# A change to a kernel

A Trainium2 kernel in Tile. Each change is traced through the code before it is run; then its result is given, and at the end why.

## The inputs

From the reference program:

~~~python
D_MODEL = 1024
BATCH = 1
SEQ = 512
DEPTH = 2
D_MIX = D_MODEL
HG_HEADS = 4
HG_DK = 64
HG_DV = 64
HG_QK = HG_HEADS * HG_DK
HG_W = HG_HEADS * HG_DV
GD_HEADS = 4
GD_DK = 128
GD_DV = 128
GD_QK = GD_HEADS * GD_DK
GD_W = GD_HEADS * GD_DV
RG_W = D_MIX - HG_W - GD_W
RG_BLOCKS = 4
RG_BD = RG_W // RG_BLOCKS
RG_C = 8.0
CONV_W = 4
D_FF = 2816
CHUNK = 64
EPS = 1e-6
SPLIT_SIZES = (HG_QK, HG_QK, HG_W, HG_W, GD_QK, GD_QK, GD_W, GD_W, GD_HEADS, GD_HEADS, RG_W, RG_W)
SPLIT_POINTS = tuple(int(p) for p in np.cumsum(SPLIT_SIZES)[:-1])
N_IN = int(sum(SPLIT_SIZES))
kernel_name = 'hybrid_hgrn2_gdn_rglru_macaron'
~~~

The reference program's inputs, by name, type and shape:

~~~text
x: float32 [1, 512, 1024]
norm_ffn1: float32 [2, 1024]
ffn1_gate: float32 [2, 1024, 2816]
ffn1_up: float32 [2, 1024, 2816]
ffn1_down: float32 [2, 2816, 1024]
norm_mix: float32 [2, 1024]
w_in: float32 [2, 1024, 3592]
hg_lb: float32 [2, 256]
hg_norm_w: float32 [2, 64]
gd_conv_w: float32 [2, 4, 1536]
gd_a_log: float32 [2, 4]
gd_dt_bias: float32 [2, 4]
gd_norm_w: float32 [2, 128]
rg_conv_w: float32 [2, 4, 256]
rg_conv_b: float32 [2, 256]
rg_wr: float32 [2, 4, 64, 64]
rg_br: float32 [2, 256]
rg_wi: float32 [2, 4, 64, 64]
rg_bi: float32 [2, 256]
rg_lambda: float32 [2, 256]
w_out: float32 [2, 1024, 1024]
norm_ffn2: float32 [2, 1024]
ffn2_gate: float32 [2, 1024, 2816]
ffn2_up: float32 [2, 1024, 2816]
ffn2_down: float32 [2, 2816, 1024]
norm_final: float32 [1024]
~~~

## The kernel

This version passes the check below. Parts that the changes do not touch are left out, as marked.

~~~python
import numpy as np
import concourse.bass as bass
from concourse import mybir
F32 = mybir.dt.float32
F32R = mybir.dt.float32r
I32 = mybir.dt.int32
AF = mybir.ActivationFunctionType
ALU = mybir.AluOpType
AX = mybir.AxisListType
PSUM = bass.MemoryType.PSUM
P = 128
L = 2
D = 1024
S = 512
KT = D // P
FF = 2816
FT = FF // P
NJ = S // P
THIRDS = ((0, 8), (8, 8), (16, 6))
N_GUD = [n for _, n in THIRDS]
EPS = 1e-6
NV = 264
LEVELS = (1, 2, 4, 8, 16, 32, 64)
MASKED = LEVELS[:5]
C_N1, C_NM, C_N2 = 0, 8, 16
C_CW = 24
C_RCW = C_CW + 48
C_RCB = C_RCW + 8
C_BR = C_RCB + 2
C_BI = C_BR + 2
C_LAM = C_BI + 2
C_LB = C_LAM + 2
C_HGW = C_LB + 2
C_GDW = C_HGW + 1
C_AL = C_GDW + 1
C_DT = C_AL + 4
NPC = C_DT + 4
NPAR = L * NPC + 8
K_ID = 0
K_GT = 128
K_ONE = 256
K_LE = 384
K_I16 = 512
K_I32 = 768
K_HALF = K_I32 + 128
K_LV = K_HALF + 2
NCST = K_LV + 64 * len(MASKED)
def bc(ap, n):
    return ap[:, :, None].to_broadcast([ap.shape[0], ap.shape[1], n])
class Slots:
    def __init__(self):
        self.now, self.at, self.sides = 0, {}, []
    def fire(self, event):
        self.at[event] = self.now
    def due(self, w):
        event, n = w
        return event in self.at and self.now >= self.at[event] + n
    def add(self, line):
        self.sides.append([(None, 0), line])
        self.at.setdefault(None, 0)
    def step(self):
        for side in list(self.sides):
            if self.due(side[0]):
                try:
                    w = next(side[1])
                    if not isinstance(w, tuple):
                        key = id(side)
                        self.at[key] = self.now
                        w = (key, w)
                    side[0] = w
                except StopIteration:
                    self.sides.remove(side)
        self.now += 1
    def run(self, main):
        main = list(main)
        idle = 0
        while main or self.sides:
            for i, (need, line) in enumerate(main):
                if need is None or self.due(need):
                    del main[i]
                    for _ in line:
                        self.step()
                    idle = 0
                    break
            else:
                self.step()
                idle += 1
                assert idle < 100, (main, self.sides, self.at)
class Trunk:
    def __init__(self, tc, t):
        self.tc, self.nc, self.t = tc, tc.nc, t
        self.n = 0
        self.Y = [None] * KT
    def nm(self, s):
        self.n += 1
        return f"{s}_{self.n}"
    def tile(self, pool, shape, dt, tag, bufs=None):
        kw = {} if bufs is None else {"bufs": bufs}
        return pool.tile(list(shape), dt, tag=tag, name=self.nm(tag), **kw)
    def bank(self, tag="mm", shape=(P, S)):
        if tag == "hx":
            return self.pair()[:, 0, 0:shape[1]]
        return self.tile(self.pp, shape, F32, tag, 3)
    def pair(self):
        return self.tile(self.pp, (P, 2, S), F32, "hx", 1)
    def tmp(self, shape=(P, S), tag="tmp", dt=F32):
        return self.tile(self.tp, shape, dt, tag)
    def small(self, n, tag="sm", dt=F32):
        return self.tile(self.sp, (P, n), dt, tag)
# ... lines 110 to 133 left out
    def _load(self):
        src, n = self.units[len(self.loaded)]
        raw = self.tile(self.wp, (P, NWU), F32, "wraw", 3)
        self.nc.sync.dma_start(out=raw[:, 0:n], in_=src)
        self.loaded.append((raw, n))
    def begin(self):
        nc, x = self.nc, self.t["x"]
        z = self.tile(self.np_, (P, S), F32, "sq")
        nc.vector.memset(z[:, 0:S // 2], 0.0)
        ps = self.bank("mx")
# ... lines 144 to 146 left out
        raws = [self.tile(self.wp, (P, NWU), F32, "wraw", 3) for _ in range(2)]
        def load(i, h, e=nc.sync):
            c = slice(h * half, (h + 1) * half)
            e.dma_start(out=raws[i][:, c], in_=self.units[i][0][:, c])
        def take(k, n=1):
            nc.sync.dma_start(out=self.x[:, k:k + n, :], in_=x[:, k:k + n, :])
# ... lines 153 to 173 left out
    def _split(self, j=None):
# ... lines 175 to 177 left out
        if i >= 2 * (len(self.units) - LAST):
            hi, lo = [self.tile(self.fp, (P, n // 2), F32R, f"{t}{i}") for t in ("khi", "klo")]
        else:
            hi = self.tile(self.wp, (P, NWU // 2), F32R, "whi")
            lo = self.tile(self.wp, (P, NWU // 2), F32R, "wlo")
# ... lines 183 to 189 left out
    def weights(self):
        i = self.used
        while len(self.loaded) < min(len(self.units), i + 1 + self.AHEAD_L):
            self._load()
        while len(self.ready) < min(2 * len(self.units), 2 * i + 2 + self.AHEAD_S):
            self._split()
        self.used += 1
        return self.ready[2 * i:2 * i + 2]
    AHEAD_L = 2
    AHEAD_S = 2
    def behind(self, ins, last):
        if last is not None:
            info = mybir.DependencyInfo(mybir.DependencyClass.NoSync, mybir.DependencyReason.DATA)
            self.tc.add_manual_dep(ins.ins, last.ins.name, info, reason="one group at a time in a bank")
    def mm3(self, ps, w, x, order):
        for n, k in enumerate(order):
            self.mm3_step(ps, w, x, n, len(order), k)
    def mm3_step(self, ps, w, x, n, size, k):
        nc = self.nc
        half = size // 2
        i = n - half * (n // half)
        a, b = [t[:, i * P:(i + 1) * P] for t in w[n // half]]
        xh, xl = x[k]
        nc.tensor.matmul(ps, lhsT=a, rhs=xh, start=(n == 0), stop=False)
        nc.tensor.matmul(ps, lhsT=a, rhs=xl, start=False, stop=False)
        nc.tensor.matmul(ps, lhsT=b, rhs=xh, start=False, stop=(n == size - 1))
    def spare(self, i):
        return self.tile(self.ap_, (P, 4, S), F32, f"y{i}")
    def second(self, parts=(0, 1, 2, 3)):
        for i in parts:
            y = self.tile(self.ap_, (P, 4, S), F32R, f"y{i}")
            if i in (0, 3):
                for j in range(2):
                    self.Y[(0 if i == 0 else 6) + j] = (y[:, j, :], y[:, 2 + j, :])
            else:
                for j in range(4):
                    o = self.Y[2 + j] or (None, None)
                    self.Y[2 + j] = (y[:, j, :], o[1]) if i == 1 else (o[0], y[:, j, :])
    def parts(self, k, v):
        yh, yl = self.Y[k]
        self.nc.scalar.copy(yh, v)
        self.nc.vector.tensor_tensor(yl, v, yh.bitcast(F32), ALU.subtract)
# ... lines 232 to 251 left out
    def norm_begin(self):
        self.ssq = self.tile(self.np_, (P, S), F32, "ssq")
    def norm_add(self, k, c=slice(0, S)):
        nc = self.nc
        if k == 0:
            nc.scalar.activation(self.ssq, self.x[:, 0, :], AF.Square)
        else:
            sq = self.tile(self.np_, (P, S), F32, "sq")[:, c]
            nc.scalar.activation(sq, self.x[:, k, c], AF.Square)
            nc.vector.tensor_tensor(self.ssq[:, c], self.ssq[:, c], sq, ALU.add)
    def scaled(self, k, col):
        nc = self.nc
        w = self.par[:, col + k:col + k + 1]
        xh, xl = self.xh[:, k, :], self.xl[:, k, :]
        nc.scalar.activation(xh, self.x[:, k, :], AF.Copy, scale=w)
        nc.vector.scalar_tensor_tensor(xl, self.x[:, k, :], w, xh.bitcast(F32), ALU.mult, ALU.subtract)
    def norm_end(self, j0=0, n=NJ):
        rt = self.rstd(j0, n)
        return (rt,) + self.spread(rt, n)
    def rstd(self, j0, n, tag="hx"):
        nc = self.nc
        ps = self.bank(tag, (P, n))
        for j in range(n):
            nc.tensor.matmul(ps[:, j:j + 1], lhsT=self.ssq[:, (j0 + j) * P:(j0 + j + 1) * P],
                             rhs=self.one[:, 0:1], start=True, stop=True)
        rt = self.tile(self.np_, (P, NJ), F32, "rt", 2)[:, 0:n]
        self.rsqrt(rt, ps, n, 1.0 / D, EPS)
        return rt
    def spread(self, rt, n, tag="hx"):
# ... lines 281 to 289 left out
        rb = self.tile(self.np_, (P, S), F32, "rb")[:, 0:n * P]
        nc.scalar.copy(rb, pb)
        return pb, rb
    def ffn(self, l, f, nxt):
        nc = self.nc
        rt, _, rb = self.norm_end()
        X = [(self.xh[:, k, :], self.xl[:, k, :]) for k in range(KT)]
# ... lines 297 to 346 left out
    def last_down(self, ws):
        nc = self.nc
        n = THIRDS[2][1]
        H = S // 2
        k0 = KT - LAST
        xw = self.tile(self.fp, (P, KT, S), F32, "xw")
# ... lines 353 to 359 left out
        def down(h, i):
            k, c = k0 + i, cs[h]
            pd = self.bank("mm", (P, H))
            for m in range(n):
                self.mm3_step(pd, ws[i], [(a[:, c], b[:, c]) for a, b in self.Y[0:n]], m, n, m)
                if m == n // 2 - 1:
                    yield
            xm = self.x[:, k, c]
            nc.vector.scalar_tensor_tensor(xm, pd, 0.5, xm, ALU.mult, ALU.add)
            self.norm_add(k, c)
            nc.scalar.activation(xw[:, k, c], xm, AF.Copy, scale=w[:, k:k + 1])
            yield
        def by_tokens(k):
            for j in range(2):
                nc.tensor.transpose(tok[j][k // 4][:, (k % 4) * P:(k % 4 + 1) * P],
                                    xw[:, k, H + j * P:H + (j + 1) * P], self.ident)
        with self.tc.manual_schedule(engines={mybir.EngineType.PE}):
# ... lines 377 to 401 left out
        for i in range(4):
            j, a = i % 2, i // 2
            o = self.tile(self.fp, (P, S), F32, f"ot{i}")
# ... lines 405 to 431 left out
    def lower_bounds(self):
# ... lines 433 to 437 left out
        for l in range(L):
            d = self.small(2, f"lb_e{l}")
            nc.vector.tensor_tensor(d, a[l], mx, ALU.subtract)
            nc.scalar.activation(d, d, AF.Exp)
            e.append(d)
        s = self.small(2, "lb_s")
        nc.vector.tensor_tensor(s, e[0], e[1], ALU.add)
# ... lines 445 to 447 left out
        self.lb = self.tile(self.cp, (P, 2 * L), F32, "lb")
        self.olb = self.tile(self.cp, (P, 2 * L), F32, "olb")
# ... lines 450 to 454 left out
    def rg_rates(self):
        nc = self.nc
        v = self.small(2 * L, "rr_v")
        for l in range(L):
            c = l * NPC + C_LAM
            nc.vector.tensor_scalar(v[:, 2 * l:2 * l + 2], self.par[:, c:c + 2], -1.0, None, ALU.mult)
        y = self.small(2 * L, "rr_y")
        self.log1pexp(y, v, 2 * L)
        self.rate = self.tile(self.cp, (P, 2 * L), F32, "rate")
        nc.vector.tensor_scalar(self.rate, y, -8.0, None, ALU.mult)
    def neg_rates(self):
        nc = self.nc
        self.nea = self.tile(self.cp, (P, 4 * L), F32, "nea")
        for l in range(L):
            c = l * NPC + C_AL
            nc.scalar.activation(self.nea[:, 4 * l:4 * l + 4], self.par[:, c:c + 4], AF.Exp)
        nc.vector.tensor_scalar(self.nea, self.nea, -1.0, None, ALU.mult)
    def project(self, then, event=None):
        ps = self.bank()
        w = self.weights()
        for k in range(KT):
            self.mm3_step(ps, w, self.X, k, KT, k)
            if k % 2 and k < KT - 1:
                yield
        then(ps)
        if event is not None:
            self.sl.fire(event)
        yield
    def conv(self, ps, w, bias=None):
        nc = self.nc
        pad = self.tmp((P, S + 4))
        nc.gpsimd.memset(pad[:, 0:4], 0.0)
        nc.vector.tensor_tensor(pad[:, 4:], ps, self.rb, ALU.mult)
        c = self.tmp()
        if bias is None:
            nc.scalar.activation(c, pad[:, 4:], AF.Copy, scale=w[3])
        else:
            nc.scalar.activation(c, pad[:, 4:], AF.Identity, scale=w[3], bias=bias)
        for i in range(3):
            nc.vector.scalar_tensor_tensor(c, pad[:, 1 + i:1 + i + S], w[i], c, ALU.mult, ALU.add)
        return c
    def silu(self, out, v):
        self.nc.scalar.activation(out, v, AF.Silu)
    def out_parts(self, k, v0, v1, w):
        nc = self.nc
        y = self.tmp()
        if w is None:
            nc.vector.tensor_tensor(y, v0, v1, ALU.mult)
        else:
            nc.vector.scalar_tensor_tensor(y, v0, w, v1, ALU.mult, ALU.mult)
        self.parts(k, y)
    def mixer(self, l, nxt):
        nc = self.nc
        with self.tc.manual_schedule(engines={mybir.EngineType.PE}):
            self.mixer_in(l)
            self.mixer_out(l, nxt)
    def mixer_in(self, l):
        nc = self.nc
        self.X = [(self.xh[:, k, :], self.xl[:, k, :]) for k in range(KT)]
        self.sl = sl = Slots()
        HV = self.tile(self.mp, (P, NJ, 256), F32, "hg_v")
        ba = self.tile(self.mp, (P, NJ, 8), F32, "ba")
        pv = self.pair()
        pv = [self.bank("mx", (P, NV)) for _ in range(2)] + [pv[:, j, 0:NV] for j in range(2)]
        for q in range(4):
            w = self.weights()
            if q == 2:
                self.rt = self.rstd(0, NJ, "mx")
            for j in range(NJ):
                for kk in range(2):
                    k = 2 * q + kk
                    xh = self.xh[:, k, j * P:(j + 1) * P]
                    xl = self.xl[:, k, j * P:(j + 1) * P]
                    a, b = w[kk]
                    nc.tensor.matmul(pv[j], lhsT=xh, rhs=a, start=(k == 0), stop=False)
                    nc.tensor.matmul(pv[j], lhsT=xh, rhs=b, start=False, stop=False)
                    nc.tensor.matmul(pv[j], lhsT=xl, rhs=a, start=False, stop=(k == KT - 1))
        _, self.rb = self.spread(self.rt, NJ, "mm")
        for j in range(NJ):
            nc.vector.tensor_scalar(ba[:, j, :], pv[j][:, 256:264], self.rt[:, j:j + 1], None, ALU.mult)
        for j in range(NJ):
            nc.scalar.activation(HV[:, j, :], pv[j][:, 0:256], AF.Copy, scale=self.rt[:, j:j + 1])
        for line in (self.gdn_gates(l, ba), self.gdn_k(), self.gdn_q(), self.gdn_v(), self.gdn_core(),
                     self.hgrn(1, HV), self.hgrn(0, HV), self.hgrn_norm(HV), self.rglru(l), self.hgrn_out(l, HV),
                     self.gdn_out(l)):
            sl.add(line)
        main = []
        for i in range(28):
            if i in KIND:
                kind, n, need = KIND[i]
                main.append((MIX_ORDER.index(i), need, getattr(self, "in_" + kind)(l, n)))
        main.sort(key=lambda m: m[0])
        self.first = []
        main = [(need and (need, 0), line) for _, need, line in main]
        main += [(("y", 0), self.out_first()) for _ in range(2)]
        sl.run(main)
    def out_first(self):
        ps, w = self.bank(), self.weights()
        for n in range(KT // 2):
            self.mm3_step(ps, w, self.Y, n, KT, Y_ORDER[n])
            if n % 2:
                yield
        self.first.append((ps, w))
    def mixer_out(self, l, nxt):
        nc = self.nc
        self.norm_begin()
        for m in range(KT):
            if m < len(self.first):
                ps, w = self.first[m]
                for n in range(KT // 2, KT):
                    self.mm3_step(ps, w, self.Y, n, KT, Y_ORDER[n])
            else:
                ps = self.bank()
                self.mm3(ps, self.weights(), self.Y, Y_ORDER)
            xm = self.x[:, m, :]
            nc.vector.tensor_tensor(xm, ps, xm, ALU.add)
            self.norm_add(m)
            self.scaled(m, nxt)
    def in_gd(self, l, m):
        c0 = l * NPC + C_CW + 4 * m
        def then(ps):
            if m == 0:
                self.Q = self.tile(self.mp, (P, 4, S), F32, "r_q")
            if m == 4:
                self.kt = self.spare(3)
            if m < 4:
                out = self.Q[:, m, :]
            elif m < 8:
                out = self.kt[:, m - 4, :]
            else:
                out = self.vt[m] = self.tmp()
            c = self.conv(ps, [self.par[:, c0 + i:c0 + i + 1] for i in range(4)])
            self.silu(out, c)
        self.vt = getattr(self, "vt", {})
        return self.project(then, f"gd{m}")
    def gdn_gates(self, l, ba):
        nc = self.nc
        sl = self.sl
        c0 = l * NPC
        v3 = lambda t: t.rearrange("p (c h) -> p c h", h=4)
        self.beta = self.tile(self.mp, (P, 16), F32, "beta")
        y = self.small(16, "g_y")
        dt = self.par[:, c0 + C_DT:c0 + C_DT + 4][:, None, :].to_broadcast([P, NJ, 4])
        nc.vector.tensor_tensor(v3(y), ba[:, :, 4:8], dt, ALU.add)
        sp = self.small(16, "g_sp")
        self.log1pexp(sp, y, 16)
        self.g = self.tile(self.mp, (P, 16), F32, "g")
        nea = self.nea[:, 4 * l:4 * l + 4][:, None, :].to_broadcast([P, NJ, 4])
        nc.vector.tensor_tensor(v3(self.g), v3(sp), nea, ALU.mult)
        gh = [self.small(16, f"g_{t}", F32R) for t in "hl"]
        nc.vector.tensor_copy(gh[0], self.g)
        nc.vector.tensor_tensor(gh[1], self.g, gh[0].bitcast(F32), ALU.subtract)
        low = self.tile(self.mp, (P, 4, S), F32R, "r_q")
        gm = []
        for c in range(NJ):
            gm.append([self.tile(self.mp, (P, 4, P), F32R, "gt", 4).rearrange("p a b -> p (a b)"), low[:, c, :]])
            for t, o in zip(gh, gm[c]):
                nc.vector.tensor_tensor(o.rearrange("p (a b) -> p a b", b=P),
                                        self.le[:, None, :].to_broadcast([P, 4, P]),
                                        bc(t[:, 4 * c:4 * c + 4].bitcast(F32), P), ALU.mult)
        yield 12
        ps = self.bank("mx", (P, 3, 16))
        for i, lhs in enumerate((self.le, self.gt, self.one)):
            nc.tensor.matmul(ps[:, i, :], lhsT=lhs, rhs=self.g, start=True, stop=True)
        self.ex = self.tile(self.mp, (P, 3, 16), F32, "gex")
        nc.scalar.activation(self.ex, ps, AF.Exp)
        self.nex = self.tile(self.mp, (P, 16), F32, "gnex")
        nc.vector.tensor_scalar(self.nex, self.ex[:, 0, :], -1.0, None, ALU.mult)
        self.DT = self.tile(self.mp, (P, 16, P), F32, "DT")
        pr = self.pair()
        pd = [pr[:, 0:1, :], pr[:, 1:2, :], self.bank("mx")[:, None, :], self.bank("mx")[:, None, :]]
        for c in range(NJ):
            for i in range(2):
                nc.tensor.matmul(pd[c][:, 0, :], lhsT=self.gt_r, rhs=gm[c][i], start=(i == 0), stop=(i == 1))
        for c, p in ((0, pr), (2, pd[2]), (3, pd[3])):
            n = p.shape[1]
            dt = self.DT[:, 4 * c:4 * (c + n), :]
            nc.scalar.activation(dt.rearrange("p a b -> p (a b)"), p.rearrange("p a b -> p (a b)"), AF.Exp)
            nc.vector.tensor_tensor(dt, dt, self.le[:, None, :].to_broadcast([P, 4 * n, P]), ALU.mult)
        nc.scalar.activation(v3(self.beta), ba[:, :, 0:4], AF.Sigmoid)
        sl.fire("DT")
    def gdn_tok(self, v):
        ps = self.bank("mx", (P, NJ, P))
        for c in range(NJ):
            self.nc.tensor.transpose(ps[:, c, :], v[:, c * P:(c + 1) * P], self.ident)
        return ps
    def gdn_squares(self, ps, out):
        junk = self.gtmp()
        for c in range(NJ):
            self.nc.scalar.activation(junk[:, c, :], ps[:, c, :], AF.Square, accum_out=out[:, c:c + 1])
    def gtmp(self, shape=(P, 4, P)):
        return self.tile(self.mp, shape, F32, "gt", 4)
    def gdn_k(self):
        nc = self.nc
        sl = self.sl
        self.LT = self.spare(0).rearrange("p a (b c) -> p (a b) c", b=4)
        self.Kn = self.tile(self.mp, (P, 4 * (NJ - 1), P), F32, "Kn")
        ksq = self.tile(self.mp, (P, 4, NJ), F32, "ksq")
        hc = lambda t: t.rearrange("p (c h) d -> p h c d", h=4)
        def low(h):
            k = self.kt[:, h, :]
            ps = self.bank("mx", (P, NJ, P))
            for c in range(NJ):
                kc = k[:, c * P:(c + 1) * P]
                nc.tensor.matmul(ps[:, c, :], lhsT=kc, rhs=kc, start=True, stop=True)
            nc.vector.tensor_tensor(hc(self.LT)[:, h], ps, hc(self.DT)[:, h], ALU.mult)
        for h in range(4):
            yield (f"gd{4 + h}", GAP)
            ps = self.gdn_tok(self.kt[:, h, :])
            self.gdn_squares(ps, ksq[:, h, :])
            yield ("DT", 1)
            for c in range(NJ - 1):
                nc.scalar.activation(self.Kn[:, 4 * c + h, :], ps[:, c, :], AF.Copy,
                                     scale=self.ex[:, 1, 4 * c + h:4 * c + h + 1])
            low(h)
        ch = lambda t: t.rearrange("p (c h) -> p h c", h=4)
        rk = self.small(16, "rk")
        self.rsqrt(rk, ksq.rearrange("p h c -> p (h c)"), 16, 1.0, EPS)
        rk = rk.rearrange("p (h c) -> p h c", h=4)
        self.bk = self.tile(self.mp, (P, 16), F32, "bk")
# ... lines 675 to 679 left out
        self.ik = self.tile(self.mp, (P, 4, NJ), F32, "ik")
# ... lines 681 to 683 left out
    def gdn_q(self):
        nc = self.nc
        qsq = self.tile(self.mp, (P, 4, NJ), F32, "qsq")
# ... lines 687 to 689 left out
        self.qe = self.tile(self.mp, (P, 16), F32, "qe")
# ... lines 691 to 701 left out
    def gdn_v(self):
        nc = self.nc
        for h in range(4):
            yield (f"gd{8 + h}", GAP)
            if h == 0:
                self.V = self.tile(self.mp, (P, 16, P), F32, "gd_v")
            ps = self.gdn_tok(self.vt[8 + h])
            for c in range(NJ):
                nc.scalar.activation(self.V[:, 4 * c + h, :], ps[:, c, :], AF.Copy, scale=self.ik[:, h, c:c + 1])
        self.sl.fire("V")
    def gdn_solve(self):
        nc = self.nc
        LT = self.LT
        G = self.gtmp((P, 16, 16))
        dl, di = [self.tile(self.dp, (8, 16, 16, 16), F32, t) for t in ("dl", "di")]
# ... lines 717 to 722 left out
        for j in range(15):
            n = 15 - j
            t = self.tile(self.sp, (P, 16, 16), F32, "solve", 1)
# ... lines 726 to 740 left out
    def transposed(self, x, t):
        flat = lambda v: v.rearrange("p q t -> p (q t)")
        self.nc.vector.transpose(flat(x), flat(t))
# ... lines 744 to 751 left out
        py = self.bank("mx", (P, 16, 16))
# ... lines 753 to 756 left out
        nc.scalar.activation(y, py, AF.Copy, scale=self.half[1])
# ... lines 758 to 769 left out
        py = self.bank("mx", (P, 16, 32))
# ... lines 771 to 807 left out
    def gdn_core(self):
# ... lines 809 to 813 left out
        X = self.X_
        st = None
        osq = self.tile(self.mp, (P, 16), F32, "osq")
        for c in range(NJ):
# ... lines 818 to 845 left out
            if c < NJ - 1:
# ... lines 847 to 850 left out
                s2 = self.tile(self.mp, (P, 4, P), F32, "state", bufs=2)
                if st is None:
                    nc.vector.tensor_copy(s2, ps)
                else:
# ... lines 855 to 859 left out
            for h in range(4):
                nc.tensor.matmul(p1[:, h, :], lhsT=self.DT[:, 4 * c + h, :], rhs=vn[:, h, :], start=True, stop=True)
            if st is None:
                nc.scalar.copy(o, p1)
            else:
# ... lines 865 to 869 left out
            if c == NJ - 2:
                self.sl.fire("states")
            yield 2
        self.sl.fire("chain")
        nc.vector.tensor_tensor(osq, osq, self.qe, ALU.add)
        ro = self.tile(self.mp, (P, 16), F32, "ro")
        self.rsqrt(ro, osq, 16, 1.0 / P, 0.0)
        for c in range(NJ):
            cs = slice(4 * c, 4 * c + 4)
            o = self.Q[:, :, c * P:(c + 1) * P]
            nc.vector.tensor_tensor(o, o, bc(ro[:, cs], P), ALU.mult)
        self.sl.fire("o")
    def in_z(self, l, h):
        def then(ps):
            z = self.Kn[:, 4 * h:4 * h + 4, :] if h < NJ - 1 else self.DT[:, 0:4, :]
            self.z[h] = z = z.rearrange("p a b -> p (a b)")
            self.nc.vector.tensor_tensor(z, ps, self.rb, ALU.mult)
            self.silu(z, z)
        self.z = getattr(self, "z", {})
        return self.project(then, f"z{h}")
    def gdn_out(self, l):
        c0 = l * NPC
        yield ("o", 0)
        yield ("rg", 0)
        self.second((1, 2))
        yield 4
        for h in range(4):
            yield (f"z{h}", 3)
            ps = self.bank("mx", (P, 4, P))
            for c in range(NJ):
                self.nc.tensor.transpose(ps[:, c, :], self.Q[:, h, c * P:(c + 1) * P], self.ident)
            self.out_parts(2 + h, ps.rearrange("p a b -> p (a b)"), self.z[h],
                           self.par[:, c0 + C_GDW:c0 + C_GDW + 1])
    def in_hf(self, l, i):
        nc = self.nc
        def then(ps):
            if i == 0:
                f, qk, sd = [self.tile(self.mp, (P, n), F32, t) for n, t in ((S, "hg_f"), (2 * S, "hg_qk"), (2 * S, "hg_sd"))]
            else:
                v = self.tile(self.mp, (P, 4 * S), F32, "gd_v")
                f, qk, sd = self.tile(self.mp, (P, S), F32, "hg1f"), v[:, 0:2 * S], v[:, 2 * S:]
            self.hg[i] = d = dict(f=f, qk=qk, q=qk[:, 0:S], k=qk[:, S:], sd=sd, tot=f)
            d["sc"] = self.tile(self.mp, (P, S // 2), F32, "hg_sc", bufs=2)
            nc.vector.memset(sd.rearrange("p (g t) -> p g t", t=P)[:, :, 0:96], 0.0)
            d["kk"] = f[:, 0:(NJ - 1) * P].rearrange("p (j c) -> p j c", c=P)
            d["st"] = self.tile(self.mp, (P, NJ - 1, P), F32, f"hg_st{i}")
            f, k = d["f"], d["k"]
            nc.vector.tensor_tensor(f, ps, self.rb, ALU.mult)
            nc.scalar.activation(f, f, AF.Sigmoid)
            o = 2 * l + i
            nc.vector.tensor_scalar(f, f, self.olb[:, o:o + 1], self.lb[:, o:o + 1], ALU.mult, ALU.add)
            nc.vector.tensor_scalar(k, f, -1.0, 1.0, ALU.mult, ALU.add)
        self.hg = getattr(self, "hg", {})
        return self.project(then)
    def in_hq(self, l, i):
        def then(ps):
            q = self.hg[i]["q"]
            self.nc.vector.tensor_tensor(q, ps, self.rb, ALU.mult)
            self.silu(q, q)
        return self.project(then, f"hq{i}")
    def hgrn_level(self, i, H):
        nc = self.nc
        d = self.hg[i]
        q, k, sd = d["q"], d["k"], d["sd"]
        if H == 1:
            nc.vector.tensor_tensor(q, q, d["f"], ALU.mult)
        elif H > 1:
            nb, h = S // H, H // 2
            tv = d["tot"].rearrange("p (b two) -> p two b", two=2)
            qk = d["qk"][:, h:2 * S - h].rearrange("p (x m h) -> p x m h", x=2, h=h)[:, :, 0:2 * nb - 1:2, :]
            nc.vector.tensor_tensor(qk, qk, tv[:, :, :, None].to_broadcast([P, 2, nb, h]), ALU.mult)
            j = H.bit_length() % 2
            t2 = self.tile(self.mp, (P, (S // 4, S // 2)[j < 1]), F32, f"hg_t{j}{i}")[:, 0:nb]
            nc.vector.tensor_tensor(t2, tv[:, 0], tv[:, 1], ALU.mult)
            d["tot"] = t2
        if H == P:
            return
        ps = self.pair()
        st = sd.rearrange("p (g t) -> p g t", t=P)
        if H <= 16:
            n = 16 if H else 32
            half = lambda v: v.rearrange("p (b two h) -> p b two h", two=2, h=H)[:, :, 1, :] if H else v
            for j in range(NJ):
                for o in range(0, P, 32):
                    c = slice(j * P + o, j * P + o + 32)
                    for e in range(2):
                        r = slice(64 * e, 64 * e + 64)
                        out = ps[o:o + 32, e, j * n:(j + 1) * n]
                        if H:
                            out = out.rearrange("p (b h) -> p b h", h=H)
                        nc.tensor.matmul(out, lhsT=k[r, c], rhs=half(q[r, c]), start=True, stop=True)
            if H == 0:
                nc.vector.tensor_tensor(d["sc"].rearrange("p (e t) -> p e t", e=2), ps[:, :, 0:NJ * n],
                                        self.i32[:, None, :].to_broadcast([P, 2, NJ * n]), ALU.mult)
                return
            m = NJ * n // H
            lv = self.lvl[:, MASKED.index(H), :].bitcast(I32).rearrange("p (m h) -> p m h", h=H)
            nc.vector.copy_predicated(
                d["sc"].rearrange("p (e m two h) -> p e m two h", e=2, two=2, h=H)[:, :, :, 1, :],
                lv[:, None].to_broadcast([P, 2, m, H]), ps[:, :, 0:NJ * n].rearrange("p e (m h) -> p e m h", h=H))
            if H == 16:
                sc = d["sc"].rearrange("p (g t) -> p g t", t=32)
                for o in range(0, P, 32):
                    nc.scalar.copy(st[o:o + 32, :, o:o + 32], sc[o:o + 32])
            return
        pt = ps.rearrange("p e (j t) -> p (e j) t", t=P)
        for j in range(NJ):
            for o in range(0, P, 2 * H):
                a, b = slice(o, o + H), slice(o + H, o + 2 * H)
                for e in range(2):
                    r = slice(64 * e, 64 * e + 64)
                    nc.tensor.matmul(pt[a, NJ * e + j, b], lhsT=k[r, j * P + a.start:j * P + a.stop],
                                     rhs=q[r, j * P + b.start:j * P + b.stop], start=True, stop=True)
        for o in range(0, P, 2 * H):
            nc.scalar.copy(st[o:o + H, :, o + H:o + 2 * H], pt[o:o + H, :, o + H:o + 2 * H])
# ... lines 985 to 988 left out
        ps = self.pair()[:, 0, 0:(NJ - 1) * P].rearrange("p (j t) -> p j t", t=P)
# ... lines 990 to 994 left out
        ps = self.pair()[:, 0, 0:(NJ - 1) * 64].rearrange("p (j v) -> p j v", v=64)
# ... lines 996 to 1028 left out
        nc.vector.tensor_reduce(osq.rearrange("p (j h) -> p j h", h=4)[:, :, 2 * i:2 * i + 2],
                                sq.rearrange("p j (h v) -> p j h v", h=2), AX.X, ALU.add)
    def hgrn(self, i, V):
        yield (f"hq{i}", 2 + i)
        if i == 1:
            self.hgo = self.tile(self.mp, (P, 16), F32, "hg_osq")
        for H in (0,) + LEVELS + (P,):
            self.hgrn_level(i, H)
            yield 2
        yield from self.hgrn_state(i, V)
        yield 2
        yield from self.hgrn_sum(i, V, self.hgo)
        self.sl.fire(f"hg{i}")
    def hgrn_norm(self, V):
        yield ("hg0", 0)
        yield ("hg1", 0)
        ro = self.tile(self.mp, (P, 16), F32, "hg_ro")
        self.rsqrt(ro, self.hgo, 16, 1.0 / 64, 64 * EPS)
        for j in range(NJ):
            o = V[:, j, :].rearrange("p (h v) -> p h v", h=4)
            self.nc.vector.tensor_tensor(o, o, bc(ro[:, 4 * j:4 * j + 4], 64), ALU.mult)
        self.sl.fire("hgv")
    def in_hg(self, l, i):
        def then(ps):
            g = self.hgg[i] = self.hgqk[:, S:] if i == 0 else self.tile(self.mp, (P, S), F32, "hg1f")
            self.nc.vector.tensor_tensor(g, ps, self.rb, ALU.mult)
            self.silu(g, g)
        self.hgg = getattr(self, "hgg", {})
        return self.project(then, f"hg_g{i}")
    def hgrn_out(self, l, V):
        nc = self.nc
        c0 = l * NPC
        yield ("hgv", 2)
        yield ("merged", 0)
        for i in range(2):
            yield (f"hg_g{i}", 2)
            if i == 0:
                self.second((0,))
            pt = self.pair()[:, 0, :].rearrange("p (j t) -> p j t", t=P)
            for j in range(NJ):
                nc.tensor.transpose(pt[:, j, :], V[:, j, i * P:(i + 1) * P], self.ident)
            self.out_parts(i, pt.rearrange("p a b -> p (a b)"), self.hgg[i], self.par[:, c0 + C_HGW:c0 + C_HGW + 1])
        self.sl.fire("hgy")
    def in_rx(self, l, i):
        col = lambda c: self.par[:, l * NPC + c:l * NPC + c + 1]
        def then(ps):
            self.rx[i] = self.conv(ps, [col(C_RCW + 4 * i + j) for j in range(4)], col(C_RCB + i))
        self.rx = getattr(self, "rx", {})
        return self.project(then, f"rx{i}")
    def in_rg(self, l, i):
        def then(ps):
            if i == 0:
                v = self.tile(self.mp, (P, S), F32, "hg_f")
            else:
                self.hgqk = self.tile(self.mp, (P, 2 * S), F32, "hg_qk")
                v = self.hgqk[:, 0:S]
            self.rgl[i] = v
            self.nc.vector.tensor_tensor(v, ps, self.rb, ALU.mult)
            self.nc.scalar.activation(v, v, AF.Gelu_apprx_tanh)
        self.rgl = getattr(self, "rgl", {})
        return self.project(then, f"rg{i}")
    def rglru(self, l):
        nc = self.nc
        c0 = l * NPC
        col = lambda c: self.par[:, c0 + c:c0 + c + 1]
        yield ("merged", 0)
        ra = self.spare(1)
        r, a = ra[:, 0:2, :], ra[:, 2:4, :]
        bx = []
        for i in range(2):
            yield (f"rx{i}", GAP)
            xc = self.rx[i]
            if i == 0:
                igs = self.tile(self.mp, (P, 2, S), F32, "hg_sd")
# ... lines 1103 to 1107 left out
            for n, cb, s in ((0, C_BR, r[:, i, :]), (1, C_BI, ig)):
                nc.scalar.activation(s, pr[:, n, :], AF.Sigmoid, bias=col(cb + i))
            nc.vector.tensor_tensor(ig, ig, xc, ALU.mult)
            bx.append(ig)
            nc.vector.tensor_scalar(r[:, i, :], r[:, i, :], self.rate[:, 2 * l + i:2 * l + i + 1], None, ALU.mult)
        yield ("rg1", 0)
# ... lines 1114 to 1116 left out
            a2 = self.tmp()
            nc.vector.tensor_tensor(a2, a[:, i, :], a[:, i, :], ALU.mult)
            nc.vector.scalar_tensor_tensor(r[:, i, :], a2, 1.0, r[:, i, :], ALU.add, ALU.mult)
        nc.scalar.activation(r, r, AF.Sqrt)
        for i in range(2):
            nc.vector.tensor_tensor(bx[i], bx[i], r[:, i, :], ALU.mult)
            h = r[:, i, :]
            nc.vector.tensor_tensor_scan(h, a[:, i, :], bx[i], 0.0, ALU.mult, ALU.add)
            nc.vector.tensor_tensor(bx[i], h, self.rgl[i], ALU.mult)
        self.sl.fire("rg")
        yield ("chain", 0)
        self.second((3,))
        for i in range(2):
            self.parts(6 + i, bx[i])
        yield ("hgy", 0)
        self.sl.fire("y")
    def run(self):
        tc, nc, t = self.tc, self.nc, self.t
        from contextlib import ExitStack
        with ExitStack() as es:
            pool = lambda n, b, **k: es.enter_context(tc.tile_pool(name=n, bufs=b, **k))
# ... lines 1138 to 1145 left out
            self.x = self.tile(self.ap_, (P, KT, S), F32, "x")
            self.par = self.tile(self.cp, (P, NPAR), F32, "par")
            self.xh = self.tile(self.ap_, (P, KT, S), F32R, "xh")
            self.xl = self.tile(self.ap_, (P, KT, S), F32R, "xl")
            self.begin()
            self.one_r = self.tile(self.cp, (P, 2 * P), F32R, "cst_r")
            nc.gpsimd.dma_start(out=self.one_r, in_=t["cst"][:, 0:2 * P])
            self.ident_r, self.gt_r = self.one_r[:, K_ID:K_ID + P], self.one_r[:, K_GT:K_GT + P]
            self.ident, self.gt = self.ident_r.bitcast(F32), self.gt_r.bitcast(F32)
            cst = self.tile(self.cp, (P, NCST - 2 * P), F32, "cst")
            nc.sync.dma_start(out=cst, in_=t["cst"][:, 2 * P:])
            col = lambda k, n: cst[:, k - 2 * P:k - 2 * P + n]
            self.one, self.le, self.i32 = [col(k, P) for k in (K_ONE, K_LE, K_I32)]
            self.i16 = col(K_I16, 256).rearrange("p (a b) -> p a b", a=16)
            self.half = [col(K_HALF + i, 1) for i in range(2)]
            self.lvl = col(K_LV, 64 * len(MASKED)).rearrange("p (a b) -> p a b", b=P // 2)
            self.rgw = self.tile(self.cp, (P, L, 2, 2, P), F32, "rgw")
            nc.sync.dma_start(out=self.rgw, in_=t["rgw"])
# ... lines 1164 to 1166 left out
            for l in range(L):
                c0 = l * NPC
                with tc.tile_pool(name=f"f0{l}", bufs=2) as self.tp:
                    self.ffn(l, 0, c0 + C_NM)
                with tc.tile_pool(name=f"mt{l}", bufs=4) as self.tp, tc.tile_pool(name=f"mx{l}", bufs=1) as self.mp:
                    self.mixer(l, c0 + C_N2)
                with tc.tile_pool(name=f"f1{l}", bufs=2) as self.tp, tc.tile_pool(name=f"fin{l}", bufs=1) as self.fp:
                    self.ffn(l, 1, NPC + C_N1 if l + 1 < L else None)
def ffn_order(h):
    m0, n = THIRDS[h]
    o = [("gu", m0)]
    if h:
        o += [("d", (h - 1, m)) for m in range(KT)]
    o += [("gu", m) for m in range(m0 + 1, m0 + n)]
    if h == len(THIRDS) - 1:
        o += [("d", (h, m)) for m in range(KT)]
    return o
NWU = 1056
LAST = 4
Y_ORDER = (0, 1, 6, 7, 2, 3, 4, 5)
MIX_ORDER = [12, 13, 14, 15, 3, 1, 2, 0, 8, 9, 10, 11, 16, 17, 18, 19, 24, 25, 26, 27, 6, 7, 20, 21, 22, 23]
KIND = {i: ("gd", i - 8, None) for i in range(8, 20)}
KIND.update({0: ("hq", 0, None), 1: ("hq", 1, None), 2: ("hf", 0, None), 3: ("hf", 1, None)})
KIND.update({6: ("hg", 0, None), 7: ("hg", 1, None), 24: ("rx", 0, None), 25: ("rx", 1, None)})
KIND.update({26: ("rg", 0, None), 27: ("rg", 1, None)})
KIND.update({20 + h: ("z", h, "states") for h in range(4)})
GAP = 4
SOLVE = 24
def layouts(a):
    c = np.ascontiguousarray
    f = np.float32
    r = {}
    r["x"] = c(a["x"][0].T.reshape(KT, P, S).transpose(1, 0, 2))
    gu, wd = [], []
    for l in range(L):
        for n in ("ffn1", "ffn2"):
            g = [a[n + s][l].reshape(KT, P, FT, P).transpose(2, 1, 0, 3).reshape(FT, P, KT * P)
                 for s in ("_gate", "_up")]
            gu.append(np.concatenate(g, axis=2))
            d = a[n + "_down"][l].reshape(FT, P, KT, P)
            wd.append(np.concatenate([d[m0:m0 + k].transpose(2, 1, 0, 3).reshape(-1) for m0, k in THIRDS]))
    r["wgu"] = c(np.stack(gu).reshape(L, 2, FT, P, 2 * KT * P))
    r["wd"] = c(np.stack(wd).reshape(L, 2, -1))
    w = a["w_in"]
    main = np.concatenate([w[:, :, 0:3072], w[:, :, 3080:]], axis=2)
    r["win"] = c(main.reshape(L, KT, P, 28, P).transpose(0, 3, 2, 1, 4).reshape(L, 28, P, KT * P))
    wv = np.concatenate([w[:, :, 512:768], w[:, :, 3072:3080]], axis=2)
    r["wv"] = c(wv.reshape(L, KT, P, NV).transpose(0, 2, 1, 3).reshape(L, P, KT * NV))
    r["wout"] = c(a["w_out"].reshape(L, KT, P, KT, P)[:, list(Y_ORDER)].transpose(0, 3, 2, 1, 4).reshape(L, KT, P, KT * P))
    rg = np.zeros((P, L, 2, 2, P), f)
    for n, s in enumerate(("rg_wr", "rg_wi")):
        for b in range(4):
            o = 64 * (b % 2)
            rg[o:o + 64, :, n, b // 2, o:o + 64] = a[s][:, b].transpose(1, 0, 2)
    r["rgw"] = rg
    par = np.zeros((P, NPAR), f)
    for l in range(L):
        p = par[:, l * NPC:(l + 1) * NPC]
        for col, n in ((C_N1, "norm_ffn1"), (C_NM, "norm_mix"), (C_N2, "norm_ffn2")):
            p[:, col:col + 8] = a[n][l].reshape(8, P).T
        p[:, C_CW:C_CW + 48] = a["gd_conv_w"][l].reshape(4, 12, P).transpose(2, 1, 0).reshape(P, 48)
        p[:, C_RCW:C_RCW + 8] = a["rg_conv_w"][l].reshape(4, 2, P).transpose(2, 1, 0).reshape(P, 8)
        for col, n in ((C_RCB, "rg_conv_b"), (C_BR, "rg_br"), (C_BI, "rg_bi"), (C_LAM, "rg_lambda"), (C_LB, "hg_lb")):
            p[:, col:col + 2] = a[n][l].reshape(2, P).T
        p[:, C_HGW] = np.tile(a["hg_norm_w"][l], 2)
        p[:, C_GDW] = a["gd_norm_w"][l]
        p[:, C_AL:C_AL + 4] = a["gd_a_log"][l]
        p[:, C_DT:C_DT + 4] = a["gd_dt_bias"][l]
    par[:, L * NPC:] = a["norm_final"].reshape(8, P).T
    r["par"] = par
    cst = np.zeros((P, NCST), f)
    i = np.arange(P)
    cst[:, K_ID:K_ID + P] = np.eye(P)
    cst[:, K_ONE:K_ONE + P] = 1
    cst[:, K_LE:K_LE + P] = i[:, None] <= i[None]
    cst[:, K_GT:K_GT + P] = i[:, None] > i[None]
    cst[:, K_I16:K_I16 + 256] = np.eye(16).reshape(-1)
    s, t = i[:, None] % 32, i[None, :32]
    cst[:, K_I32:K_I32 + P] = np.tile(s == t, NJ)
    cst[:, K_HALF] = i % 32 < 16
    cst[:, K_HALF + 1] = i % 32 >= 16
    for n, H in enumerate(MASKED):
        m = (s // (2 * H) == t // (2 * H)) & (s % (2 * H) < H) & (t % (2 * H) >= H)
        m = m[:, np.nonzero(t[0] % (2 * H) >= H)[0]]
        cst[:, K_LV + n * 64:K_LV + (n + 1) * 64] = np.tile(m, NJ)
    r["cst"] = cst
    return r
def kernel(**inputs):
# ... lines 1255 to 1259 left out
    t = {n: nc.dram_tensor("in_" + n, a.shape, F32, kind="ExternalInput").ap() for n, a in arrays.items()}
    t["out"] = nc.dram_tensor("out_0_dram", (P, 2, KT * S // 2), F32, kind="ExternalOutput").ap()
# ... lines 1262 to 1269 left out
~~~

## The check

Each version is built for the chip and then run in the instruction-level simulator with its race detector on. The run must end, and the outputs must be finite and agree with the reference within bounds. A version can fail by a data race, a semaphore race, a deadlock, NaN or inf, wrong values, a read of memory that it has not written, or a refusal by the build. The simulator fills memory that was never written with NaN and refuses most reads of bytes that still belong to an earlier tile. Tile gives a tile its slot at its first write; tiles of one tag take their slots in the order in which the code first writes them, while other ready work may be reordered; a deadlock over slots is found when the kernel is built.

## Change 1, to the kernel above

~~~diff
--- before.py
+++ after.py
@@ -55,9 +55,10 @@
     def due(self, w):
         event, n = w
         return event in self.at and self.now >= self.at[event] + n
-    def add(self, line):
-        self.sides.append([(None, 0), line])
-        self.at.setdefault(None, 0)
+    def add(self, line, n=0):
+        key = id(line)
+        self.sides.append([(key, n), line])
+        self.at[key] = self.now
     def step(self):
         for side in list(self.sides):
             if self.due(side[0]):
@@ -476,15 +477,22 @@
             self.mm3_step(ps, w, self.X, k, KT, k)
             if k % 2 and k < KT - 1:
                 yield
-        then(ps)
-        if event is not None:
-            self.sl.fire(event)
+        rest = then(ps)
+        def finish(n):
+            while n is not None:
+                yield n
+                n = next(rest, None)
+            if event is not None:
+                self.sl.fire(event)
+        line = finish(next(rest))
+        self.sl.add(line, next(line))
         yield
     def conv(self, ps, w, bias=None):
         nc = self.nc
         pad = self.tmp((P, S + 4))
         nc.gpsimd.memset(pad[:, 0:4], 0.0)
         nc.vector.tensor_tensor(pad[:, 4:], ps, self.rb, ALU.mult)
+        yield 1
         c = self.tmp()
         if bias is None:
             nc.scalar.activation(c, pad[:, 4:], AF.Copy, scale=w[3])
@@ -505,7 +513,7 @@
         self.parts(k, y)
     def mixer(self, l, nxt):
         nc = self.nc
-        with self.tc.manual_schedule(engines={mybir.EngineType.PE}):
+        with self.tc.manual_schedule(engines={mybir.EngineType.PE, mybir.EngineType.Activation}):
             self.mixer_in(l)
             self.mixer_out(l, nxt)
     def mixer_in(self, l):
@@ -583,7 +591,8 @@
                 out = self.kt[:, m - 4, :]
             else:
                 out = self.vt[m] = self.tmp()
-            c = self.conv(ps, [self.par[:, c0 + i:c0 + i + 1] for i in range(4)])
+            c = yield from self.conv(ps, [self.par[:, c0 + i:c0 + i + 1] for i in range(4)])
+            yield 2
             self.silu(out, c)
         self.vt = getattr(self, "vt", {})
         return self.project(then, f"gd{m}")
@@ -593,6 +602,7 @@
         c0 = l * NPC
         v3 = lambda t: t.rearrange("p (c h) -> p c h", h=4)
         self.beta = self.tile(self.mp, (P, 16), F32, "beta")
+        nc.scalar.activation(v3(self.beta), ba[:, :, 0:4], AF.Sigmoid)
         y = self.small(16, "g_y")
         dt = self.par[:, c0 + C_DT:c0 + C_DT + 4][:, None, :].to_broadcast([P, NJ, 4])
         nc.vector.tensor_tensor(v3(y), ba[:, :, 4:8], dt, ALU.add)
@@ -604,10 +614,10 @@
         gh = [self.small(16, f"g_{t}", F32R) for t in "hl"]
         nc.vector.tensor_copy(gh[0], self.g)
         nc.vector.tensor_tensor(gh[1], self.g, gh[0].bitcast(F32), ALU.subtract)
-        low = self.tile(self.mp, (P, 4, S), F32R, "r_q")
+        parts = [self.tile(self.mp, (P, 4, S), F32R, t) for t in ("gd_v", "r_q")]
         gm = []
         for c in range(NJ):
-            gm.append([self.tile(self.mp, (P, 4, P), F32R, "gt", 4).rearrange("p a b -> p (a b)"), low[:, c, :]])
+            gm.append([t[:, c, :] for t in parts])
             for t, o in zip(gh, gm[c]):
                 nc.vector.tensor_tensor(o.rearrange("p (a b) -> p a b", b=P),
                                         self.le[:, None, :].to_broadcast([P, 4, P]),
@@ -631,7 +641,6 @@
             dt = self.DT[:, 4 * c:4 * (c + n), :]
             nc.scalar.activation(dt.rearrange("p a b -> p (a b)"), p.rearrange("p a b -> p (a b)"), AF.Exp)
             nc.vector.tensor_tensor(dt, dt, self.le[:, None, :].to_broadcast([P, 4 * n, P]), ALU.mult)
-        nc.scalar.activation(v3(self.beta), ba[:, :, 0:4], AF.Sigmoid)
         sl.fire("DT")
     def gdn_tok(self, v):
         ps = self.bank("mx", (P, NJ, P))
@@ -884,6 +893,7 @@
             z = self.Kn[:, 4 * h:4 * h + 4, :] if h < NJ - 1 else self.DT[:, 0:4, :]
             self.z[h] = z = z.rearrange("p a b -> p (a b)")
             self.nc.vector.tensor_tensor(z, ps, self.rb, ALU.mult)
+            yield 1
             self.silu(z, z)
         self.z = getattr(self, "z", {})
         return self.project(then, f"z{h}")
@@ -894,7 +904,7 @@
         self.second((1, 2))
         yield 4
         for h in range(4):
-            yield (f"z{h}", 3)
+            yield (f"z{h}", 2)
             ps = self.bank("mx", (P, 4, P))
             for c in range(NJ):
                 self.nc.tensor.transpose(ps[:, c, :], self.Q[:, h, c * P:(c + 1) * P], self.ident)
@@ -915,6 +925,7 @@
             d["st"] = self.tile(self.mp, (P, NJ - 1, P), F32, f"hg_st{i}")
             f, k = d["f"], d["k"]
             nc.vector.tensor_tensor(f, ps, self.rb, ALU.mult)
+            yield 1
             nc.scalar.activation(f, f, AF.Sigmoid)
             o = 2 * l + i
             nc.vector.tensor_scalar(f, f, self.olb[:, o:o + 1], self.lb[:, o:o + 1], ALU.mult, ALU.add)
@@ -925,6 +936,7 @@
         def then(ps):
             q = self.hg[i]["q"]
             self.nc.vector.tensor_tensor(q, ps, self.rb, ALU.mult)
+            yield 1
             self.silu(q, q)
         return self.project(then, f"hq{i}")
     def hgrn_level(self, i, H):
@@ -1029,7 +1041,7 @@
         nc.vector.tensor_reduce(osq.rearrange("p (j h) -> p j h", h=4)[:, :, 2 * i:2 * i + 2],
                                 sq.rearrange("p j (h v) -> p j h v", h=2), AX.X, ALU.add)
     def hgrn(self, i, V):
-        yield (f"hq{i}", 2 + i)
+        yield (f"hq{i}", 1 + i)
         if i == 1:
             self.hgo = self.tile(self.mp, (P, 16), F32, "hg_osq")
         for H in (0,) + LEVELS + (P,):
@@ -1052,6 +1064,7 @@
         def then(ps):
             g = self.hgg[i] = self.hgqk[:, S:] if i == 0 else self.tile(self.mp, (P, S), F32, "hg1f")
             self.nc.vector.tensor_tensor(g, ps, self.rb, ALU.mult)
+            yield 1
             self.silu(g, g)
         self.hgg = getattr(self, "hgg", {})
         return self.project(then, f"hg_g{i}")
@@ -1061,7 +1074,7 @@
         yield ("hgv", 2)
         yield ("merged", 0)
         for i in range(2):
-            yield (f"hg_g{i}", 2)
+            yield (f"hg_g{i}", 1)
             if i == 0:
                 self.second((0,))
             pt = self.pair()[:, 0, :].rearrange("p (j t) -> p j t", t=P)
@@ -1072,7 +1085,7 @@
     def in_rx(self, l, i):
         col = lambda c: self.par[:, l * NPC + c:l * NPC + c + 1]
         def then(ps):
-            self.rx[i] = self.conv(ps, [col(C_RCW + 4 * i + j) for j in range(4)], col(C_RCB + i))
+            self.rx[i] = yield from self.conv(ps, [col(C_RCW + 4 * i + j) for j in range(4)], col(C_RCB + i))
         self.rx = getattr(self, "rx", {})
         return self.project(then, f"rx{i}")
     def in_rg(self, l, i):
@@ -1084,6 +1097,7 @@
                 v = self.hgqk[:, 0:S]
             self.rgl[i] = v
             self.nc.vector.tensor_tensor(v, ps, self.rb, ALU.mult)
+            yield 1
             self.nc.scalar.activation(v, v, AF.Gelu_apprx_tanh)
         self.rgl = getattr(self, "rgl", {})
         return self.project(then, f"rg{i}")
@@ -1096,7 +1110,7 @@
         r, a = ra[:, 0:2, :], ra[:, 2:4, :]
         bx = []
         for i in range(2):
-            yield (f"rx{i}", GAP)
+            yield (f"rx{i}", 2)
             xc = self.rx[i]
             if i == 0:
                 igs = self.tile(self.mp, (P, 2, S), F32, "hg_sd")
@@ -1117,6 +1131,7 @@
             a2 = self.tmp()
             nc.vector.tensor_tensor(a2, a[:, i, :], a[:, i, :], ALU.mult)
             nc.vector.scalar_tensor_tensor(r[:, i, :], a2, 1.0, r[:, i, :], ALU.add, ALU.mult)
+        yield 2
         nc.scalar.activation(r, r, AF.Sqrt)
         for i in range(2):
             nc.vector.tensor_tensor(bx[i], bx[i], r[:, i, :], ALU.mult)
@@ -1190,7 +1205,7 @@
 KIND.update({6: ("hg", 0, None), 7: ("hg", 1, None), 24: ("rx", 0, None), 25: ("rx", 1, None)})
 KIND.update({26: ("rg", 0, None), 27: ("rg", 1, None)})
 KIND.update({20 + h: ("z", h, "states") for h in range(4)})
-GAP = 4
+GAP = 1
 SOLVE = 24
 def layouts(a):
     c = np.ascontiguousarray
~~~

### Trace

**Step 1, hunks in order.**
- `Slots.add(line, n=0)`: keys a side by `id(line)` and stamps `self.now`; the `None` key goes.
- `project`: `then(ps)` is now a generator. Its first part runs inline; the rest becomes a side, and the event fires when it ends.
- `conv`: `yield 1` between `pad` and `c` (tag `tmp`, 4 slots).
- `mixer`: Activation joins PE in `manual_schedule`.
- `in_gd`: `yield from`, then `yield 2` before `silu`.
- `gdn_gates`: `beta` Sigmoid moved up; high parts move from four `gt` tiles to one `gd_v` tile, low parts stay in `r_q`.
- `in_z`, `in_hf`, `in_hq`, `in_hg`, `in_rg`: `yield 1` before the ACT function.
- Waits: z 3→2, hq 2+i→1+i, hg_g 2→1, rx GAP→2; GAP 4→1.
- `rglru`: `yield 2` before Sqrt.

**Step 2, generator plumbing.** `next(rest)` runs `then` to its first yield and returns 1. `finish(1)` yields 1 on `next(line)`, so `add(line, 1)` is called. When due, `n = next(rest, None)` resumes. For `in_hq` it returns None, the loop ends, the event fires, and StopIteration removes the side. For `in_gd`, `n` is 2, so the side waits two more. Every `then` passed to `project` in the printed code now yields at least once; `in_rx` does so through `conv`. Could a recycled id confuse a wait? A waited key is the id of a live generator or side list, and each key is stamped on use. Nothing printed reads `at[None]` afterwards, since `need is None` is tested first. Closed.

**Step 3, clock by hand.** A projection yields at k=1, 3, 5 and at the end: four steps. gd4 runs `then` at 3, its `c` at 4, silu at 6, and fires at 6; `gdn_k` resumes at 6+1=7, formerly 3+4=7. gd8 is the 13th line: start 48, `then` 51, `c` 52, silu and event 54, `gdn_v` at 55, formerly 55. hq1: `then` 23, event 24, `hgrn(1)` at 26, formerly 26. hq0: 31, 32, 33, formerly 33. z and hg_g keep their totals. rx0: `then` 67, event 68, resume 70, formerly 71; `self.rx[i]` is assigned before the event. Apart from `rglru`, the steps computed here are preserved.

**Step 4, is any value consumed before its deferred writer?** hf has no event: its continuation runs at 20 for i=1 and 28 for i=0, ahead of level 0 at 26 and 33. `k` and `f` are therefore emitted before their readers. `vt[8]` is named at 51 but written by silu at 54; the transpose comes at 55. rg1 fires only after its Gelu, and rg0's Gelu is four steps earlier. Each z silu precedes its event, and `out_parts` waits for that. The PSUM source `ps` is read only before the yield in every `then`, so no `mm` bank is held longer. Closed.

**Step 5, the `gd_v` slot.** One buffer in `mp`, three successive tiles: the gates' parts, hf1's `v`, then `self.V`. Sizes are 4·512·4 = 16·128·4 = 8192 bytes, so the tag does not grow. The gates write it at step 0, on VectorE, for all four c, both halves; the matmuls read it at step 12. hf1 first writes its tile at 19. Does the slot wait point forward? No: the last gates reader stands in PE order before hf1's own matmuls. Both operands remain F32R (`gt_r` and the parts), and `t[:, c, :]` is (P, 512), matching the rearrange to (4, 128). `r_q` passes to `Q` at gd0, step 35, also later.

**Step 6, `gd_v` again, now with ACT in code order.** `self.V` is first written by an ACT copy at 55, and its slot needs `hgrn(1)` finished. Nine levels run from 26 to 42, and the state begins at 44. Any ACT instruction of `hgrn(1)` emitted after 55 would sit behind the V copy, a cycle. The yields inside `hgrn_state` and `hgrn_sum` are partly left out. Eleven steps stand between 44 and 55, while the visible stages use gaps of 2. No printed line establishes the cycle; this stays the main residual risk.

**Step 7, PSUM under ordered ACT.** At 7 `gdn_k` takes an `mx` bank and keeps it until 13. At 12 the gates take a small `mx` bank, then two more; three slots exist. The last of these (c=3) waits for the `Exp` of the small bank. That Exp precedes the DT exps in ACT code and depends only on earlier matmuls. PE waits and ACT advances. The gates' pair (`hx`) waits for `pv` readers, the HV copies, which are emitted before any side. Closed.

**Step 8, `tmp` slots.** Writes run pad8 51, c8 52, vt8 54, pad9 55, c9 56, vt9 58, pad10 59. c9 can take pad8's slot, whose last reader is at 52. At pad10 the live tile is vt9, read at step 59, and c8, vt8 and pad9 are finished. For rx, two held `c` tiles plus one pad make three. Later `a2` tiles come after `rglru` has consumed rx. Four slots suffice.

**Step 9, weights at the tail.** `out_first` keeps w of units A and B open. `weights()` for B also splits C. If the left-out split copies use ACT, would they wait for a half used only after `gdn_out`? `mm3_step` uses `w[0]` for n 0..3, so A's first half is already used, and B's first half is used by PE without needing C. With four slots per tag this drains; the slot count and split engine are left out, so nothing stronger can be said.

**Step 10, moved Sigmoid, Sqrt and the remaining reuse.** `beta` is written from `ba`, which VectorE fills before the sides start; `beta` has one tile per layer. The `yield 2` only delays "rg"; `gdn_out` and "y" wait for it. `second((1, 2))` follows "rg", so y1 is free of `ra`. `igs` on `hg_sd` starts at 70 or later, after `hgrn(0)` began state at 51. z on `Kn` still needs "states". In `mixer_out`, `scaled` overwrites `xh` after every projection in PE order. The Trainium skill's page on ScalarE activation LUTs says that functions come in table sets and that switching costs time; loads are placed before activations that need them, so the new order costs at most time.

**Step 11, weighing.** Data, shapes and event order hold. The riskiest new access is the ACT write of `self.V` at 55 behind `hgrn(1)`; the retained step distances favour it, though some lines are unseen. A slot deadlock is the only serious alternative. The forecast is that the version passes.

Verdict before the run: it passes the check (chance of passing: 77 in 100).

### Result

The version passed the check. It also gave the right result on a Trainium2 chip.

## Why change 1 passed

A near version deadlocked:

~~~text
DeadlockException: Deadlock detected!
Tile wraw_643_3341 (needed by I-3342, InstDMACopy from kernel.py::138) is waiting for a slot of tag 'wraw' of pool 'weights' (bufs=3); all of that tag's slots are held by wraw_606_3145, wraw_616_3199, wraw_624_3243.
Tile gt_614_3193 (needed by I-3194, InstActivation from kernel.py::653) is waiting for a slot of tag 'gt' of pool 'mx0' (bufs=4); all of that tag's slots are held by gt_595_3106, gt_596_3109, gt_597_3112, gt_598_3115.
If the tiles on a line above must be live at the same time, raise bufs= for their tag or give some of them another tag.
  line 1277, in kernel: with tile.TileContext(nc) as tc:
~~~

From that version to this one:

~~~diff
--- before.py
+++ after.py
@@ -615,8 +615,8 @@
         nc.vector.tensor_copy(gh[0], self.g)
         nc.vector.tensor_tensor(gh[1], self.g, gh[0].bitcast(F32), ALU.subtract)
-        low = self.tile(self.mp, (P, 4, S), F32R, "r_q")
+        parts = [self.tile(self.mp, (P, 4, S), F32R, t) for t in ("gd_v", "r_q")]
         gm = []
         for c in range(NJ):
-            gm.append([self.tile(self.mp, (P, 4, P), F32R, "gt", 4).rearrange("p a b -> p (a b)"), low[:, c, :]])
+            gm.append([t[:, c, :] for t in parts])
             for t, o in zip(gh, gm[c]):
                 nc.vector.tensor_tensor(o.rearrange("p (a b) -> p a b", b=P),
~~~

The easiest place to break was the first ACT write of `junk = self.gtmp()` in `gdn_squares`, once `mixer` put Activation in `manual_schedule` with PE.

The near version took the gates' high parts from tag `gt` with 4 slots, one per c, so all four were written at step 0. Their readers, the matmuls in `gdn_gates`, follow `yield 12`. `gdn_k` emits its junk Square at step 7. The message shows this: `gt_614_3193`, needed by an InstActivation, waits while gt_595 to gt_598 hold every slot.

With ACT in code order, nothing on ACT emitted later may pass that Square. PE must also do the projection matmuls emitted before step 12. Their weights likely depend on ACT work behind the Square: `wraw_643_3341` also waits for a slot. The engine of the split is in left-out lines, so this link is likely, not shown.

`gm.append([t[:, c, :] for t in parts])` takes the high parts from `gd_v`, leaving `gt` free for the junk tile. `gd_v` is safe there: its gates readers come at 12, before hf1's matmuls from 16 and its write at 19. In the kernel before the change, the same `gt` tiles stood, but ACT was outside `manual_schedule`, so other ready ACT work could go ahead. The rule comes from the message and the stated slot rules.

The trace in hindsight. No conclusion is false here. One number in step 5 is loose: 35 is the step of the `tile()` call for `Q`, while its first write, which takes the `r_q` slot, is the silu at 38; that is still after the readers at 12. But the trace never tested tag `gt`: step 1 noted that the high parts left it, and no step asked what `junk` in `gdn_squares` would wait for if they had stayed. Step 7 followed the Exp and "PE waits and ACT advances" without that slot, though its banks are right. Step 5 decided the half that matters, the lifetime of `gd_v`: written at 0, read at 12, reused at 19. The run settles the slot doubt of step 6 (`self.V` at 55 behind `hgrn(1)`) and of step 9 (the open weights at the tail); both rested on left-out lines. The result on the chip was also right.

To carry over. When an engine is added to `manual_schedule`, check each first write on that engine that needs a slot: the readers that free the slot must not depend on work emitted later on the same engine. Here that meant comparing the step of the junk Square (7) with the step of the matmuls reading the four `gt` tiles (12).
